# A change to a kernel

A Trainium2 kernel in raw Bass. Each change is traced through the code before it is run; then its result is given, and at the end why.

## The inputs

From the reference program:

~~~python
D_MODEL = 1024
BATCH = 1
SEQ = 512
DEPTH = 1
MEM_LEN = 256
FOX_HEADS = 8
FOX_HEAD_DIM = 64
DSA_HEADS = 8
DSA_HEAD_DIM = 64
IDX_HEADS = 8
IDX_DIM = 64
MEM_HEADS = 4
MEM_HEAD_DIM = 128
BRANCH_WIDTH = 512
N_BRANCHES = 3
D_FF = 2816
ROPE_THETA = 10000.0
Q_BLOCK = 128
TOPK_MAX = 256
EPS = 1e-6
SPLIT_SIZES = (
    BRANCH_WIDTH, BRANCH_WIDTH, BRANCH_WIDTH,
    FOX_HEADS,
    BRANCH_WIDTH, DSA_HEAD_DIM, DSA_HEAD_DIM,
    IDX_HEADS * IDX_DIM, IDX_DIM, IDX_HEADS,
    BRANCH_WIDTH,
    N_BRANCHES * D_MODEL,
)
SPLIT_POINTS = tuple(int(v) for v in np.cumsum(SPLIT_SIZES)[:-1])
D_IN = int(sum(SPLIT_SIZES))
D_MIX = D_MODEL
C_CONV = D_MIX // 2
C_POOL = D_MIX - C_CONV
CONV_HEADS = 8
CONV_WIDTH = 31
POOL_WINDOWS = (2, 4, 8, 16)
N_POOL_GROUPS = len(POOL_WINDOWS)
POOL_GROUP = C_POOL // N_POOL_GROUPS
D_IN_2 = 2 * C_CONV + C_POOL
D_FF_2 = ((8 * D_MODEL // 3 + 255) // 256) * 256
RMS_EPS = 1e-6
LN_EPS = 1e-5
_drawn_inputs = setup_inputs
def setup_inputs(seed=0):
    out = dict(first_inputs(seed))
    for name, value in second_inputs(seed + 1).items():
        if name != "x":
            out[name + "_2"] = value
    return out
def setup_inputs(seed=0):
    import zlib
    import numpy as np
    out = dict(_drawn_inputs(seed))
    spreads = {}
    factors = {'ffn1_norm': 4.72,
     'mix_norm': 4.511,
     'mem_norm': 8.0,
     'fox_q_norm': 8.0,
     'fox_k_norm': 8.0,
     'dsa_q_norm': 8.0,
     'dsa_k_norm': 8.0,
     'mem_q_norm': 8.0,
     'mem_k_norm': 8.0,
     'ffn2_norm': 6.614,
     'b_in_2': 38.186,
     'b_dw_2': 20.163,
     'ln_g_2': 84.683,
     'ln_b_2': 200.0,
     'g_mix_2': 8.0,
     's_pool_2': 8.0,
     'g_ffn_2': 8.0}
    for name, (base, spread) in spreads.items():
        noise = np.random.default_rng([zlib.crc32(name.encode()), seed]).standard_normal(out[name].shape)
        drawn = base * np.exp(spread * noise) if base else spread * noise
        out[name] = __import__('jax').numpy.asarray(drawn.astype(out[name].dtype))
    for name, factor in factors.items():
        out[name] = (out[name] * factor).astype(out[name].dtype)
    return out
~~~

## The kernel

This version passes the check below. Parts that the changes do not touch are left out, as marked.

~~~python
from contextlib import ExitStack
import numpy as np
import concourse.bass as bass
from concourse import mybir
ALU = mybir.AluOpType
ACT = mybir.ActivationFunctionType
F32 = mybir.dt.float32
F32R = mybir.dt.float32r
BF16 = mybir.dt.bfloat16
I32 = mybir.dt.int32
P = 128
D = 1024
S = 512
MEM = 256
DK = D // P
# ... lines 16 to 18 left out
HD = 64
MHEADS = 4
FF = 2816
FC = FF // P
QB = S // P
TOPK = min(256, S // 4)
TAPS = 31
# ... lines 26 to 35 left out
RING = 4
LEAD = 2
FIRST = ((0, slice(0, 2 * P)), (0, slice(2 * P, 4 * P)), (1, slice(0, 4 * P)), (0, slice(4 * P, 8 * P)),
         (1, slice(4 * P, 8 * P)))
# ... lines 40 to 42 left out
IN_STEPS = (["ik"] + ["fq"] * 4 + ["fk"] * 4 + ["iq", "mq", "iq", "dq"] + ["fv", "km", "vm", "dq"] * 3
            + ["fv", "km", "vm", "dk", "mq", "iq", "mq", "mq", "iq"])
GATES = 3 * DK
# ... lines 46 to 52 stand in the diff
U_IN = U_DN1 + N_DN
U_BR = U_IN + N_IN
U_WO = U_BR + N_BR
U_GU2 = U_WO + N_WO
U_DN2 = U_GU2 + N_GU
# ... lines 58 to 106 left out
def build(nc, T):
    ctx = ExitStack()
    with ctx:
        base = [16512]
        def at(name, shape, dt, offset=None):
            size = int(np.prod(shape[1:])) * 4
            if offset is None:
                offset = base[0]
                base[0] += size + (-size) % 32
            return nc.alloc_sbuf_tensor_at(name, shape, dt, offset=offset)
        raw_at = base[0]
        raw = at("raw_weights", [P, RING, DK * P], F32)
        wl = at("weights_low", [P, RING, DK * P], F32R, raw_at)
        wh = at("weights_high", [P, RING, DK * P], F32R)
        h = at("residual", [P, DK, S], F32)
        x_at = base[0]
        xh = at("input_high", [P, DK, S], F32R)
        xl = at("input_low", [P, DK, S], F32R)
        big = base[0]
        base[0] += 2 * FC * S * 4
        K2 = S * 4
        hid_a = at("hidden_first", [P, 12, S], F32, x_at + 4 * K2)
        hid_b = at("hidden_rest", [P, FC - 12, S], F32, big + 12 * K2)
        hl_a = at("hidden_low_first", [P, 12, S], F32R, x_at + 4 * K2)
        hl_b = at("hidden_low_rest", [P, FC - 12, S], F32R, big + 12 * K2)
        hh_a = at("hidden_high_first", [P, 4, S], F32R, x_at)
# ... lines 133 to 140 stand in the diff
        fv = at("fox_v", [P, QB, BW], F32, big + 5 * K2)
        fk = at("fox_k", [P, 4, S], F32, big + 9 * K2)
# ... lines 143 to 169 left out
        ident = at("identity", [P, P], F32)
        ones = at("ones", [P, P], F32)
# ... lines 172 to 177 stand in the diff
        psum_a = at("pool_sum_a", [P, PADW + S], F32, base[0])
        km = at("mem_k", [P, 4, MEM], F32)
        psum_b = at("pool_sum_b", [P, PADW + S], F32, base[0])
# ... lines 181 to 185 left out
        mx8 = at("top8", [P, 8], F32)
        stat = at("softmax_stats", [P, 3, 4], F32)
# ... lines 188 to 196 stand in the diff
        def v(name, c=0):
            o = VEC_COLS[name][0] + c
# ... lines 199 to 217 left out
        bank = [ctx.enter_context(nc.psum_tensor(f"bank{i}", [P, S], F32)) for i in range(8)]
        sems = {}
        def sem(name):
            if name not in sems:
                sems[name] = ctx.enter_context(nc.semaphore(name))
            return sems[name]
        raw_loaded = [sem(f"raw_loaded{i}") for i in range(RING)]
        high_done, low_done, unit_done = sem("high_done"), sem("low_done"), sem("unit_done")
# ... lines 226 to 281 left out
        GAIN = {"ffn1": "ffn1_norm", "ffn2": "ffn2_norm", "ffn3": "g_ffn_2"}
        def hidden(f):
            return hid_a[:, f, :] if f < 12 else hid_b[:, f - 12, :]
# ... lines 285 to 288 left out
        def before(name, count):
            return ("g1", "g2", "g3").index(name) * count
        def halves_of(tile):
            return tile.rearrange("p (a n) -> p a n", n=HALF)
# ... lines 293 to 354 left out
        def _(pool):
            def low_part(u, i=None):
                pool.wait_ge(high_done, u + 1 if i is None else i * RING + (u + 1))
                pool.tensor_tensor(wl[:, u % RING, :], raw[:, u % RING, :], wh[:, u % RING, :].bitcast(F32),
                                   ALU.subtract).then_inc(low_done, 1)
# ... lines 360 to 369 left out
            def add_square(total, square):
                pool.tensor_tensor(total, total, square, ALU.add).then_inc(sem("squares_added"), 1)
                added_up[0] += 1
                pool.wait_ge(sem("squares_added"), added_up[0])
            def add_squares(name):
                for m in range(1, POOL_SQUARES):
                    pool.wait_ge(sem("input_square"), fed(name, m))
# ... lines 377 to 401 stand in the diff
            gate_up_lows("g1", DVE_LOWS, U_GU1)
            low_parts(U_DN1, U_IN + 2)
            add_squares("mix")
            pool.wait_ge(sem("squares_totalled"), totalled("mix"))
            for j in range(2, len(IN_STEPS) + 2):
# ... lines 407 to 412 left out
                if IN_STEPS[i] in NORM:
                    k, n = upto_step(IN_STEPS, NORM, i), tokens(IN_STEPS[i])
                    pool.wait_ge(sem("in_square_high"), k)
                    pool.tensor_tensor(sq_low[k % 2][:, 0:n], sq_in[k % 2][:, 0:n], sq_high[k % 2][:, 0:n].bitcast(F32),
                                       ALU.subtract).then_inc(sem("in_square_low"), 1)
            for g in range(GATES):
# ... lines 419 to 423 left out
                pool.tensor_tensor(gate_slot(g), gate_slot(g), rstd[:, :], ALU.mult).then_inc(sem("gates_scaled"), 1)
# ... lines 425 to 450 left out
        def _(pe):
            def products(out, u, k, rh, rl, start, stop):
# ... lines 453 to 456 left out
            def project(u, out, rh, rl, low_at, n=S, inside=None, behind=None, low=low_done):
                pe.wait_ge(low, low_at)
                for k in range(DK):
                    mm = products(out, u, k, rh[:, k, 0:n], rl[:, k, 0:n], k == 0, k == DK - 1)
                    if k == DK - 1:
                        mm.then_inc(unit_done, 1)
                    if k == behind:
                        inside()
# ... lines 465 to 500 left out
            def sums(name):
# ... lines 502 to 514 left out
            def gate_up(name, feed, u0):
                pair_start(feed, u0, bank[0][:, :], bank[1][:, :])
                if feed == "ffn1":
                    project(u0 + 2, bank[2][:, :], xh, xl, len(FIRST) + 1, inside=lambda: sums(feed), behind=DK - 1,
                            low=sem("first_low"))
                    project(u0 + 3, bank[3][:, :], xh, xl, len(FIRST) + 2, inside=lambda: spread_factor(feed), behind=2,
                            low=sem("first_low"))
                else:
# ... lines 523 to 566 stand in the diff
                        spread_unit(u0 + 4 + c, hh_b[:, bass.ds(i * 4 + c, 1), :].rearrange("p a n -> p (a n)"),
                                    hl_a[:, bass.ds(i * 4 + (c + 4), 1), :].rearrange("p a n -> p (a n)"), i * 4 + (u0 + c + 5))
                for f in range(12, FC - 2):
                    pe.wait_ge(sem("ff_split"), before(name, FC) + f + 1)
                    spread_unit(u0 + f, hidden_high(f), hidden_low(f), u0 + f + 1)
                pe.wait_ge(sem("ff_split"), before(name, FC) + FC)
# ... lines 573 to 587 left out
            def stepped(fill):
                n_steps = len(IN_STEPS)
                for j in range(2, n_steps + FLUSH):
                    if j == 2:
                        pair_start("mix", U_IN, proj[0][:, :], proj[1][:, :])
                    if j < n_steps:
# ... lines 594 to 599 left out
                        project(U_IN + j, proj[j % 3][:, 0:n], rh, rl, U_IN + j + 1, n,
                                    inside=lambda: spread_factor("mix") if j == 2 else head_sums(j - 2),
                                    behind=1 if j == 2 or late_sums(j - 2) else None)
# ... lines 603 to 898 left out
        def _(act):
            def high(u, i=None):
                wait, trip = (lambda c: c) if i is None else (lambda c: i * 4 + c), u // RING + 1
                act.wait_ge(raw_loaded[u % RING], 16 * trip if i is None else i * 16 + 16 * trip)
                if u >= RING or i is not None:
                    act.wait_ge(unit_done, wait(u - RING + 1))
                act.copy(wh[:, u % RING, :], raw[:, u % RING, :]).then_inc(high_done, 1)
            def after(u, i=None):
                if u + LEAD < UNITS:
                    high(u + LEAD, i=i)
# ... lines 909 to 916 left out
            def feed_root(name, src, n=QB, count=D, bias=0):
                act.wait_ge(sem("norm_sum"), nth(name))
                act.activation(root[:, 0, 0:n], src[:, 0:n], ACT.Sqrt, bias=eps[:, bias:bias + 1], scale=1.0 / count
                               ).then_inc(sem("norm_root"), 1)
# ... lines 921 to 932 left out
            def stepped():
                n_steps = len(IN_STEPS)
                for j in range(n_steps + FLUSH):
# ... lines 936 to 953 left out
                    if 0 <= i < n_steps and IN_STEPS[i] in NORM:
# ... lines 955 to 957 left out
                        act.activation(norm_banks[k % 2][:, 0:n], norm_banks[k % 2][:, 0:n], ACT.Sqrt, bias=eps[:, 0:1],
                                       scale=float(heads(kind)) / P).then_inc(sem("in_rooted"), 1)
# ... lines 960 to 979 left out
                    if 0 <= i < n_steps and IN_STEPS[i] in ROPE:
# ... lines 981 to 987 left out
                        for to in range(0, HD if kind in ("dk", "ik") else P, half):
                            of = to + (half if to % HD == 0 else -half)
# ... lines 990 to 994 left out
                    for t, step in ((ki, 0), (kd, IN_STEPS.index("dk"))):
                        if j == step + 4:
                            act.wait_ge(sem("in_roped"), upto_step(IN_STEPS, ROPE, step))
                            act.dma_start(t[HD:P, :], t[0:HD, :]).then_inc(sem("shared_keys"), 16)
            def gate_up(name, feed_name, u0):
                def silu(c, at):
                    act.wait_ge(sem("ff_gate"), before(name, FC) + at)
# ... lines 1002 to 1054 stand in the diff
            def rotary_tables():
                act.wait_ge(sem("angles"), 1)
                act.activation(turns[:, :], ang[:, :], ACT.Abs).then_inc(sem("act_own"), 1)
                act.activation(sin[:, :], ang[:, :], ACT.Sin).then_inc(sem("sine"), 1)
                act.wait_ge(sem("act_own"), 1)
                act.activation(cos[:, :], turns[:, :], ACT.Sin, bias=eps[:, 2:3], scale=-1.0
                               ).then_inc(sem("sine"), 1)
            def down(name, u0, loads=(), between=None):
                for f in range(FC - 2):
                    after(u0 + f)
                    if f == 0:
                        act.wait_ge(unit_done, u0)
# ... lines 1067 to 1070 left out
                for dst, src, name in loads:
                    act.dma_start(dst, T[src]).then_inc(sem(name), 16)
# ... lines 1073 to 1185 left out
            def stack(c):
                act.wait_ge(sem("glu_done"), c + 1)
                for b in range(STACK // 2, STACK):
                    for s in range(STACK):
                        act.dma_start(stacked_part(c, b, s), glu_part(c, b)).then_inc(sem(f"stacked_high{c}"), 16)
# ... lines 1191 to 1260 left out
        def _(dve):
            owned = [0]
            def own(ins):
                owned[0] += 1
                ins.then_inc(sem("dve_own"), 1)
                dve.wait_ge(sem("dve_own"), owned[0])
            def low(name, gain, m):
# ... lines 1268 to 1293 left out
            def factor(name):
# ... lines 1295 to 1300 left out
                dve.tensor_copy(rstd[:, :], bank[5][:, :]).then_inc(sem(f"{name}_factor"), 1)
                dve.wait_ge(sem(f"{name}_factor"), 1)
            def feed(name, gain, gathered, u_last, share, parts=True, count=DK):
                for m in range(count):
                    if m < DK - 1:
                        dve.wait_ge(sem(f"{gathered}_gathered"), m + 1)
                    else:
                        dve.wait_ge(unit_done, u_last + 1)
# ... lines 1309 to 1315 left out
            def gate_up(name, feed_name, u0):
                def plain(c):
                    p = c % 2
                    dve.wait_ge(unit_done, u0 + 2 * c + 1)
                    dve.tensor_tensor(tiles[p][:, :], bank[2 * p][:, :], rstd[:, :], ALU.mult
                                      ).then_inc(sem("ff_gate"), 1)
# ... lines 1322 to 1410 stand in the diff
                    dve.tensor_tensor(hidden_low(f), hidden(f), hidden_high(f).bitcast(F32), ALU.subtract
                                      ).then_inc(sem("ff_split"), 1)
            def stepped():
                n_steps = len(IN_STEPS)
                for j in range(n_steps + FLUSH):
                    if j - MEM_STEP == 12:
                        inverse("mem", MEM // P)
                    if j < n_steps:
# ... lines 1419 to 1424 left out
                        dve.wait_ge(unit_done, U_IN + j + 1)
# ... lines 1426 to 1429 left out
                    if 0 <= i < n_steps and IN_STEPS[i] in TURN:
# ... lines 1431 to 1433 left out
                        src = bank[4 + k % 2][:, 0:n].rearrange("p (b f) -> p b f", f=P)
                        if kind in ("fv", "vm"):
                            dst = fv if kind == "fv" else vm
# ... lines 1437 to 1439 left out
                        else:
                            for b in range(QB):
                                ins = dve.tensor_tensor(forget[:, 0, b, :], src[:, b, 0:HEADS],
# ... lines 1443 to 1448 left out
                    if 0 <= i < n_steps and IN_STEPS[i] in NORM:
# ... lines 1450 to 1453 left out
                        gain = ({"f": "fox_", "d": "dsa_", "m": "mem_", "k": "mem_"}[kind[0]]
# ... lines 1455 to 1605 left out
            for m in range(DK):
# ... lines 1607 to 1611 left out
                for n in range(3):
                    ins = dve.tensor_tensor(tiles[n][:, :], bank[3 * (m % 2) + n][:, :], gate_slot(n * DK + m),
# ... lines 1614 to 1662 left out
            def taps():
                for c, count in DVE_TAPS.items():
                    for k in range(count):
# ... lines 1666 to 1668 left out
                        else:
                            ins = dve.scalar_tensor_tensor(out=conv[:, c, :] if k == count - 1 else total, in0=src,
# ... lines 1671 to 1742 left out
            def last_residual():
                dve.wait_ge(unit_done, UNITS)
# ... lines 1745 to 1759 left out
def column_units(w):
    n = w.shape[1] // P
    return w.reshape(DK, P, n, P).transpose(2, 1, 0, 3).reshape(n, P, DK * P)
def row_units(w):
    return w.reshape(-1, P, D)
# ... lines 1765 to 1771 stand in the diff
    return np.concatenate([pools.reshape(4, P, DK * P), row_units(w[:BW])])
def in_units(w, w_mem):
    sizes = (BW, BW, BW, HEADS, BW, HD, HD, BW, HD, HEADS, BW, 3 * D)
    fq, fk, fv, ff, dq, dk, dv, iq, ik, iw, mq, g = np.split(w, np.cumsum(sizes)[:-1], axis=1)
    pad = np.zeros((D, P - HD - 2 * HEADS), w.dtype)
    cols = {"ik": np.concatenate([ik, ff, iw, pad], axis=1), "dk": np.concatenate([dk, dv], axis=1),
# ... lines 1778 to 1854 left out
~~~

## The check

Each version is built for the chip and then run in the instruction-level simulator with its race detector on. The run must end, and the outputs must be finite and agree with the reference within bounds. A version can fail by a data race, a semaphore race, a deadlock, NaN or inf, wrong values, a read of memory that it has not written, or a refusal by the build. The simulator fills memory that was never written with NaN and refuses most reads of bytes that still belong to an earlier tile.

## Change 1, to the kernel above

~~~diff
--- before.py
+++ after.py
@@ -46,7 +46,7 @@
 PLAIN = 4
 MIXED = FC - PLAIN
 HALF = S // 2
-D_OF, E_OF, F_OF, G_OF, B21, B22, B11, B12 = range(8)
+ND_OF, E_OF, NF_OF, NG_OF, B21, B22, B11, B12 = range(8)
 N_GU, N_DN, N_IN, N_BR, N_WO, N_IN2, N_WO2 = 2 * FC, FC, len(IN_STEPS) + GATES, 12, 8, 12, 8
 U_GU1 = 0
 U_DN1 = U_GU1 + N_GU
@@ -133,8 +133,6 @@
         hh_b = at("hidden_high_mid", [P, 14, S], F32R, big + 22 * K2)
         hh_c = at("hidden_high_end", [P, 4, S], F32R, big + 39 * K2)
         xmix = [at(f"input_mixed{k}", [P, 7, S], F32R, big + o * K2) for k, o in enumerate((0, 22, 29, 36))]
-        sums = [at(f"weight_sum{e}", [P, S], F32, big + (7 + e) * K2) for e in range(3)]
-        sum_l = [at(f"weight_sum_low{e}", [P, S], F32R, big + (7 + e) * K2) for e in range(3)]
         sum_h = [at(f"weight_sum_high{e}", [P, S], F32R, big + o * K2) for e, o in enumerate((10, 11, 43))]
         fq = at("fox_q", [P, 4, S], F32, big)
         kd = at("dsa_k", [P, S], F32, big + 4 * K2)
@@ -172,6 +170,7 @@
         bd = at("ones_by_head", [P, P], F32)
         cmask = at("causal_mask", [P, S], F32)
         rstd = at("token_factor", [P, S], F32)
+        cos_at = base[0]
         sig = at("glu_gate", [P, 2, S], F32, base[0])
         cos = at("rope_cos", [P, S], F32)
         sin = at("rope_sin", [P, S], F32)
@@ -188,9 +187,13 @@
         root = at("token_root", [P, 2, QB], F32)
         t_at = base[0]
         tiles = [at(f"tile{i}", [P, S], F32) for i in range(9)]
-        xsum = [at("input_sums0", [P, 8, HALF], F32, big + 12 * K2), at("input_sums1", [P, 8, HALF], F32, t_at + 4 * K2)]
-        work = at("pair_work", [P, 2, 4, HALF], F32, t_at + 2 * K2)
-        sixth = at("pair_sixth", [P, 2, HALF], F32, t_at + 6 * K2)
+        xsum = [at("input_sums0", [P, 8, HALF], F32, big + 12 * K2), at("input_sums1", [P, 8, HALF], F32, t_at + 4 * K2),
+                at("input_sums2", [P, 8, HALF], F32, cos_at)]
+        copies = at("product_copies", [P, 2, 3, HALF], F32, t_at + 4 * K2)
+        sums = [at(f"weight_sum{e}", [P, S], F32, o) for e, o in enumerate((*(big + (7 + e) * K2 for e in range(3)), cos_at + 5 * K2))]
+        sum_l = [at(f"weight_sum_low{e}", [P, S], F32R, o)
+                 for e, o in enumerate((*(big + (7 + e) * K2 for e in range(3)), cos_at + 5 * K2))]
+        quarter_low = at("quarter_low", [P, S], F32R, cos_at + 4 * K2)
         ident_h = at("identity_half", [P, P], BF16)
         mask_h = at("causal_mask_half", [P, P], BF16, big + 28 * K2 + 1536)
         assert base[0] <= 229368, base[0]
@@ -377,25 +380,40 @@
                     add_square(tiles[0][:, :], tiles[m][:, :])
             def mixed_input_low(name, k):
                 pool.wait_ge(sem("xmix_high"), before(name, 4) + k + 1)
-                pool.tensor_tensor(xmix[k][:, :, HALF:], xsum[k % 2][:, 0:7, :], xmix[k][:, :, 0:HALF].bitcast(F32),
-                                   ALU.subtract).then_inc(sem("xmix_low_first"), 1)
+                pool.tensor_tensor(xmix[k][:, :, HALF:], xsum[k][:, 0:7, :], xmix[k][:, :, 0:HALF].bitcast(F32),
+                                   ALU.subtract).then_inc(sem("xmix_low_pool"), 1)
             def gate_up_lows(name, first, u0):
+                def pair_low(q, i=None):
+                    def at(n, step):
+                        return n if i is None else i * step + n
+                    up, gate = u0 + 2 * (PLAIN + q), u0 + 2 * (PLAIN + q) + 1
+                    pool.wait_ge(sem("sum_low"), before(name, 72) + at(4 * q + 3, 8))
+                    pool.wait_ge(high_done, at(gate + 1, 4))
+                    for u in (up, gate):
+                        w = slice(S, 2 * S)
+                        pool.tensor_tensor(wl[:, u % RING, w], raw[:, u % RING, w], wh[:, u % RING, w].bitcast(F32),
+                                           ALU.subtract).then_inc(low_done, 1)
+                def next_quarter(q, i=None):
+                    def at(n, step):
+                        return n if i is None else i * step + n
+                    u = u0 + 2 * (PLAIN + q)
+                    pool.wait_ge(high_done, at(u + 1, 4))
+                    if q:
+                        pool.wait_ge(sem("copied"), before(name, 3 * MIXED) + at(3 * q - 2, 6))
+                    pool.tensor_tensor(quarter_low[:, :], raw[:, u % RING, 0:S], wh[:, u % RING, 0:S].bitcast(F32),
+                                       ALU.subtract).then_inc(sem("quarter_low"), 1)
                 for u in range(first, u0 + 2 * PLAIN):
                     low_part(u)
-                    if u in (u0 + 4, u0 + 5):
+                    if u in (u0 + 5, u0 + 6):
                         mixed_input_low(name, u - u0 - 4)
-                with pool.Fori(0, MIXED // 2) as i:
+                next_quarter(0)
+                with pool.Fori(0, MIXED // 2 - 1) as i:
                     for c in range(2):
-                        u = u0 + 2 * (PLAIN + c)
-                        for e in range(2):
-                            pool.wait_ge(sem("sum_high"), before(name, 54) + i * 6 + (3 * c + e + 1))
-                            pool.wait_ge(sem("sums"), before(name, 72) + i * 8 + (4 * c + 2 * e + 2))
-                            pool.tensor_tensor(sum_l[e][:, :], sums[e][:, :], sum_h[e][:, :].bitcast(F32), ALU.subtract
-                                               ).then_inc(sem("sum_low"), 1)
-                        pool.wait_ge(high_done, i * 4 + (u + 2))
-                        for s in (u % RING, (u + 1) % RING):
-                            pool.tensor_tensor(wl[:, s, :], raw[:, s, :], wh[:, s, :].bitcast(F32), ALU.subtract
-                                               ).then_inc(low_done, 1)
+                        pair_low(c, i)
+                        next_quarter(c + 1, i)
+                pair_low(MIXED - 2)
+                next_quarter(MIXED - 1)
+                pair_low(MIXED - 1)
             pool.wait_ge(sem("first_low"), len(FIRST) + DVE_LOWS - 2)
             pool.sem_inc(low_done, DVE_LOWS)
             pool.wait_ge(sem("squares_totalled"), DK - 1)
@@ -523,44 +541,65 @@
                     project(u0 + 2, bank[2][:, :], xh, xl, u0 + 3, inside=lambda: spread_factor(feed), behind=1)
                     project(u0 + 3, bank[3][:, :], xh, xl, u0 + 4)
                 for c in range(2, PLAIN):
-                    pe.wait_ge(sem("ff_banks"), before(name, FC) + c - 1)
+                    pe.wait_ge(sem("ff_banks"), before(name, PLAIN) + c - 1)
                     for g in range(2):
-                        u = u0 + 2 * c + g
-                        project(u, bank[2 * (c % 2) + g][:, :], xh, xl, u + 1)
-                pe.wait_ge(sem("xmix_low_first"), before(name, 2) + 2)
-                pe.wait_ge(sem("xmix_low_last"), before(name, 2) + 2)
-                with pe.Fori(0, MIXED // 2) as i:
+                        u, last = u0 + 2 * c + g, (c, g) == (PLAIN - 1, 1)
+                        project(u, bank[2 * (c % 2) + g][:, :], xh, xl, u + 1, behind=4 if last else None,
+                                inside=lambda: first_product(name, u0 + 2 * PLAIN))
+                with pe.Fori(0, MIXED // 2 - 1) as i:
                     for c in range(2):
-                        pe.wait_ge(sem("ff_banks"), before(name, FC) + i * 2 + (c + PLAIN - 1))
-                        mixed_pair(name, i, c, u0 + 2 * (PLAIN + c))
-            def mixed_product(out, high, low, of):
+                        mixed_pair(name, c, u0 + 2 * (PLAIN + c), i)
+                mixed_pair(name, MIXED - 2, u0 + N_GU - 4)
+                mixed_pair(name, MIXED - 1, u0 + N_GU - 2)
+            def mixed_product(out, high, low, of, first=True):
                 for k in range(4):
                     w = slice(k * P, (k + 1) * P)
-                    pe.matmul(out, high[:, w], xmix[k][:, of, 0:HALF], start=k == 0, stop=False)
-                    pe.matmul(out, low[:, w], xmix[k][:, of, 0:HALF], start=False, stop=False)
-                    mm = pe.matmul(out, high[:, w], xmix[k][:, of, HALF:], start=False, stop=k == 3)
+                    pe.matmul(out, high[:, w], xmix[k][:, of, 0:HALF], start=first and k == 0, stop=False,
+                              skip_group_check=not first)
+                    pe.matmul(out, low[:, w], xmix[k][:, of, 0:HALF], start=False, stop=False, skip_group_check=not first)
+                    mm = pe.matmul(out, high[:, w], xmix[k][:, of, HALF:], start=False, stop=k == 3,
+                                   skip_group_check=not first)
                 return mm
-            def mixed_pair(name, i, c, u):
-                gate, up, b = u % RING, (u + 1) % RING, 4 - 4 * c
+            def first_product(name, up):
+                pe.wait_ge(sem("xmix_low_pool"), before(name, 2) + 2)
+                pe.wait_ge(sem("xmix_low"), before(name, 2) + 2)
+                pe.wait_ge(sem("ff_hidden"), before(name, FC) + PLAIN - 1)
+                pe.wait_ge(sem("quarter_low"), before(name, MIXED) + 1)
+                mixed_product(bank[0][:, 0:HALF], wh[:, up % RING, 0:S], quarter_low, B11).then_inc(sem("products"), 1)
+            def mixed_pair(name, p, u, i=None):
+                def at(n, step):
+                    return n if i is None else i * (2 * step) + n
+                up, gate, b = u % RING, (u + 1) % RING, 2 * (p % 2)
                 first, second = slice(0, HALF), slice(HALF, S)
-                pe.wait_ge(sem("sum_low"), before(name, 36) + i * 4 + (2 * c + 1))
-                mixed_product(bank[b + 1][:, first], sum_h[0], sum_l[0], G_OF).then_inc(sem("sums_read"), 1)
-                pe.wait_ge(sem("sum_low"), before(name, 36) + i * 4 + (2 * c + 2))
-                mixed_product(bank[b][:, second], sum_h[1], sum_l[1], E_OF).then_inc(sem("sums_read"), 1)
-                pe.wait_ge(sem("last_sum_low"), before(name, 18) + i * 2 + (c + 1))
-                mixed_product(bank[b + 2][:, second], sum_h[2], sum_l[2], B22).then_inc(sem("sums_read"), 1)
-                pe.wait_ge(low_done, i * 4 + (u + 1))
-                mixed_product(bank[b + 1][:, second], wh[:, gate, 0:S], wl[:, gate, 0:S], D_OF)
-                mixed_product(bank[b + 2][:, first], wh[:, gate, S:2 * S], wl[:, gate, S:2 * S], F_OF).then_inc(unit_done, 1)
-                pe.wait_ge(low_done, i * 4 + (u + 2))
-                mixed_product(bank[b][:, first], wh[:, up, 0:S], wl[:, up, 0:S], B11).then_inc(sem("six"), 1)
-                mixed_product(bank[b + 3][:, first], wh[:, up, S:2 * S], wl[:, up, S:2 * S], B21).then_inc(unit_done, 1)
+                chain, other, single = bank[b][:, first], bank[b + 1][:, second], bank[b + 1][:, first]
+                low_at, copied_at = before(name, 72), before(name, 3 * MIXED)
+                pe.wait_ge(sem("sum_low"), at(low_at + 4 * p + 1, 4))
+                pe.wait_ge(sem("copied"), at(copied_at + 3 * p + 1, 3))
+                mixed_product(chain, sum_h[1], sum_l[1], E_OF, first=False).then_inc(sem("products"), 1)
+                pe.wait_ge(sem("sum_low"), at(low_at + 4 * p + 2, 4))
+                mixed_product(other, sum_h[0], sum_l[0], NG_OF).then_inc(sem("products"), 1)
+                pe.wait_ge(low_done, at(u + 1, 2))
+                mixed_product(single, wh[:, up, S:2 * S], wl[:, up, S:2 * S], B21).then_inc(unit_done, 1)
+                pe.wait_ge(sem("sum_low"), at(low_at + 4 * p + 3, 4))
+                pe.wait_ge(sem("copied"), at(copied_at + 3 * p + 2, 3))
+                mixed_product(chain, wh[:, gate, 0:S], wl[:, gate, 0:S], ND_OF, first=False
+                              ).then_inc(sem("products"), 1)
+                if i is not None or p < MIXED - 1:
+                    pe.wait_ge(sem("quarter_low"), at(before(name, MIXED) + p + 2, 1))
+                    pe.wait_ge(sem("ff_hidden"), at(before(name, FC) + PLAIN + p, 1))
+                    mixed_product(bank[2 - b][:, first], wh[:, (u + 2) % RING, 0:S], quarter_low, B11
+                                  ).then_inc(sem("products"), 1)
+                pe.wait_ge(sem("sum_low"), at(low_at + 4 * p + 4, 4))
+                pe.wait_ge(sem("copied"), at(copied_at + 3 * p + 3, 3))
+                mixed_product(other, sum_h[2], sum_l[2 + p % 2], B22, first=False).then_inc(sem("products"), 1)
+                pe.wait_ge(low_done, at(u + 2, 2))
+                pe.wait_ge(sem("ff_gate"), at(before(name, FC) + PLAIN + p + 1, 1))
+                mixed_product(chain, wh[:, gate, S:2 * S], wl[:, gate, S:2 * S], NF_OF, first=False).then_inc(unit_done, 1)
             def down(name, u0):
-                pe.wait_ge(sem("ff_banks"), before(name, FC) + FC - 1)
                 for f in range(4):
                     pe.wait_ge(sem("ff_split"), before(name, FC) + f + 1)
                     spread_unit(u0 + f, hidden_high(f), hidden_low(f), u0 + f + 1,
-                                first=(4, 5, 6, 7, 0, 1, 2, 3) if f == 0 else (), held=(0, "ff_banks", before(name, FC) + FC))
+                                first=(4, 5, 6, 7, 0, 1, 2, 3) if f == 0 else (), held=(0, "ff_hidden", before(name, FC) + FC))
                 with pe.Fori(0, 2) as i:
                     for c in range(4):
                         pe.wait_ge(sem("ff_split"), before(name, FC) + i * 4 + (c + 5))
@@ -1002,53 +1041,73 @@
                     act.activation(tiles[c][:, :], tiles[c][:, :], ACT.Silu).then_inc(sem("ff_silu"), 1)
                 def mixed_input(k):
                     act.wait_ge(sem("xmix_made"), before(name, 4) + k + 1)
-                    act.copy(xmix[k][:, :, 0:HALF], xsum[k % 2][:, 0:7, :]).then_inc(sem("xmix_high"), 1)
-                def take_sixth(c, at):
-                    act.wait_ge(sem("six"), before(name, 18) + at)
-                    act.copy(sixth[:, c, :], bank[4 - 4 * c][:, 0:HALF]).then_inc(sem("sixth_out"), 1)
-                def sum_highs(q, i=None):
+                    act.copy(xmix[k][:, :, 0:HALF], xsum[k % 3][:, 0:7, :]).then_inc(sem("xmix_high"), 1)
+                def copy_product(dst, src, at):
+                    act.wait_ge(sem("products"), before(name, 5 * MIXED) + at)
+                    act.copy(dst, src).then_inc(sem("copied"), 1)
+                def sum_high(dst, src, at):
+                    act.wait_ge(sem("sums"), before(name, 72) + at)
+                    act.copy(dst, src).then_inc(sem("sum_high"), 1)
+                def silu_pair(p, i=None):
                     def at(n, step):
-                        return n if i is None else i * step + n
-                    u = u0 + 2 * (PLAIN + q)
-                    act.wait_ge(sem("sums"), before(name, 72) + at(4 * q + 1, 8))
-                    act.copy(sum_h[0][:, :], sums[0][:, :]).then_inc(sem("sum_high"), 1)
-                    high(u + 1, i=i)
-                    act.wait_ge(sem("sums"), before(name, 72) + at(4 * q + 2, 8))
-                    act.copy(sum_h[1][:, :], sums[1][:, :]).then_inc(sem("sum_high"), 1)
-                    act.wait_ge(sem("sums"), before(name, 72) + at(4 * q + 3, 8))
+                        return n if i is None else i * (2 * step) + n
+                    b = bank[2 * (p % 2)]
+                    act.wait_ge(unit_done, at(u0 + 2 * (PLAIN + p) + 2, 2))
+                    act.wait_ge(sem("ff_gate"), at(before(name, FC) + PLAIN + p + 1, 1))
+                    act.activation(b[:, :], b[:, :], ACT.Silu, scale=-1.0).then_inc(sem("ff_silu"), 1)
+                def frame(p, i=None):
+                    def at(n, step):
+                        return n if i is None else i * (2 * step) + n
+                    u, c, b = u0 + 2 * (PLAIN + p) + 2, p % 2, 2 * (p % 2)
+                    more = i is not None or p < MIXED - 1
+                    gate = (u + 1) % RING
                     high(u, i=i)
-                    act.wait_ge(sem("sums"), before(name, 72) + at(4 * q + 4, 8))
-                    act.copy(sum_h[2][:, :], sums[2][:, :]).then_inc(sem("sum_high"), 1)
-                for c in range(PLAIN):
-                    if c == 2 or (u0 and c < 2):
-                        after(u0 + 2 * c)
-                    if c == 0:
-                        feed_root(feed_name, bank[4])
-                        if u0:
-                            after(u0 + 1)
-                    silu(c % 2, c + 1)
-                    if c == 2 or (u0 and c == 1):
-                        after(u0 + 2 * c + 1)
-                    if c == 0:
-                        mixed_input(0)
-                        mixed_input(1)
-                    elif c < 3:
-                        mixed_input(c + 1)
-                    if c == 2:
-                        sum_highs(0)
-                sum_highs(1)
+                    if p >= 0:
+                        copy_product(copies[:, c, 1, :], bank[b][:, 0:HALF], at(5 * p + 2, 5))
+                        copy_product(copies[:, c, 2, :], bank[b + 1][:, HALF:S], at(5 * p + 3, 5))
+                    if more:
+                        act.wait_ge(raw_loaded[gate], at(16 * ((u + 1) // RING + 1), 8))
+                        act.wait_ge(unit_done, at(u + 1 - RING + 1, 2))
+                        act.copy(wh[:, gate, S:2 * S], raw[:, gate, S:2 * S]).then_inc(high_done, 1)
+                        sum_high(sum_h[0][:, :], sums[0][:, :], at(4 * p + 5, 4))
+                        sum_high(sum_h[1][:, :], sums[1][:, :], at(4 * p + 6, 4))
+                        sum_high(wh[:, gate, 0:S], raw[:, gate, 0:S], at(4 * p + 7, 4))
+                        if p >= 0:
+                            copy_product(copies[:, 1 - c, 0, :], bank[2 - b][:, 0:HALF], at(5 * p + 5, 5))
+                            act.wait_ge(sem("products"), before(name, 5 * MIXED) + at(5 * p + 6, 5))
+                        sum_high(sum_h[2][:, :], sums[2 + (p + 1) % 2][:, :], at(4 * p + 8, 4))
+                    else:
+                        high(u + 1)
+                if u0:
+                    after(u0)
+                feed_root(feed_name, bank[4])
+                if u0:
+                    after(u0 + 1)
+                mixed_input(0)
+                silu(0, 1)
+                if u0:
+                    after(u0 + 2)
+                    after(u0 + 3)
+                mixed_input(1)
+                mixed_input(2)
+                silu(1, 2)
+                after(u0 + 4)
+                after(u0 + 5)
+                mixed_input(3)
+                silu(0, 3)
+                frame(-1)
+                copy_product(copies[:, 0, 0, :], bank[0][:, 0:HALF], 1)
+                silu(1, 4)
                 with act.Fori(0, MIXED // 2 - 1) as i:
                     for c in range(2):
-                        take_sixth(c, i * 2 + (c + 1))
-                        silu(c, i * 2 + (PLAIN + c + 1))
-                        sum_highs(c + 2, i)
-                for c in range(2):
-                    take_sixth(c, MIXED - 1 + c)
-                    silu(c, FC - 1 + c)
-                    high(u0 + N_GU + c)
-                    if c == 0:
-                        for f in range(4):
-                            hidden_split(name, f)
+                        frame(c, i)
+                        silu_pair(c, i)
+                frame(MIXED - 2)
+                silu_pair(MIXED - 2)
+                frame(MIXED - 1)
+                for f in range(4):
+                    hidden_split(name, f)
+                silu_pair(MIXED - 1)
             def hidden_split(name, f):
                 act.wait_ge(sem("ff_hidden"), before(name, FC) + (PLAIN + f + 1 if f < MIXED else f - MIXED + 1))
                 act.copy(hidden_high(f), hidden(f)).then_inc(sem("ff_high"), 1)
@@ -1322,89 +1381,112 @@
                     dve.wait_ge(unit_done, u0 + 2 * c + 2)
                     dve.tensor_tensor(tiles[2 + p][:, :], bank[2 * p + 1][:, :], rstd[:, :], ALU.mult
                                       ).then_inc(sem("ff_banks"), 1)
+                def plain_hidden(c):
+                    p = c % 2
                     dve.wait_ge(sem("ff_silu"), before(name, FC) + c + 1)
-                    dve.wait_ge(sem("ff_banks"), before(name, FC) + c + 1)
+                    dve.wait_ge(sem("ff_banks"), before(name, PLAIN) + c + 1)
                     dve.tensor_tensor(hidden(MIXED + c), tiles[2 + p][:, :], tiles[p][:, :], ALU.mult
                                       ).then_inc(sem("ff_hidden"), 1)
                 def mixed_input(k):
-                    t, gain = xsum[k % 2], GAIN[feed_name]
-                    if k >= 2:
-                        dve.wait_ge(sem("xmix_low_first"), before(name, 2) + k - 1)
+                    t, gain, factors = xsum[k % 3], GAIN[feed_name], halves_of(bank[5][:, :])
+                    if k >= 3:
+                        dve.wait_ge(sem("xmix_low"), before(name, 2) + k - 2)
                     own(dve.scalar_tensor_tensor(out=t[:, B11:B12 + 1, :], in0=halves_of(h[:, k, :]), scalar=v(gain, k),
-                                                 in1=halves_of(rstd[:, :]), op0=ALU.mult, op1=ALU.mult))
+                                                 in1=factors, op0=ALU.mult, op1=ALU.mult))
                     own(dve.scalar_tensor_tensor(out=t[:, B21:B22 + 1, :], in0=halves_of(h[:, k + 4, :]), scalar=v(gain, k + 4),
-                                                 in1=halves_of(rstd[:, :]), op0=ALU.mult, op1=ALU.mult))
-                    own(dve.tensor_tensor(t[:, D_OF:G_OF + 1:G_OF - D_OF, :], t[:, B12:B12 + 1, :].to_broadcast([P, 2, HALF]),
-                                          t[:, B22:B11 + 1, :], ALU.subtract))
-                    own(dve.tensor_tensor(t[:, E_OF, :], t[:, D_OF, :], t[:, B11, :], ALU.subtract))
-                    dve.tensor_tensor(t[:, F_OF, :], t[:, B21, :], t[:, E_OF, :], ALU.add).then_inc(sem("xmix_made"), 1)
+                                                 in1=factors, op0=ALU.mult, op1=ALU.mult))
+                    own(dve.tensor_tensor(t[:, ND_OF:NG_OF + 1:NG_OF - ND_OF, :], t[:, B22:B11 + 1, :],
+                                          t[:, B12:B12 + 1, :].to_broadcast([P, 2, HALF]), ALU.subtract))
+                    own(dve.scalar_tensor_tensor(out=t[:, E_OF, :], in0=t[:, ND_OF, :], scalar=-1.0, in1=t[:, B11, :],
+                                                 op0=ALU.mult, op1=ALU.subtract))
+                    dve.scalar_tensor_tensor(out=t[:, NF_OF, :], in0=t[:, B21, :], scalar=-1.0, in1=t[:, E_OF, :],
+                                             op0=ALU.mult, op1=ALU.subtract).then_inc(sem("xmix_made"), 1)
                 def mixed_input_low(k):
                     dve.wait_ge(sem("xmix_high"), before(name, 4) + k + 1)
-                    dve.tensor_tensor(xmix[k][:, :, HALF:], xsum[k % 2][:, 0:7, :], xmix[k][:, :, 0:HALF].bitcast(F32),
-                                      ALU.subtract).then_inc(sem("xmix_low_last"), 1)
-                def weight_sums(q, i=None):
+                    dve.tensor_tensor(xmix[k][:, :, HALF:], xsum[k % 3][:, 0:7, :], xmix[k][:, :, 0:HALF].bitcast(F32),
+                                      ALU.subtract).then_inc(sem("xmix_low"), 1)
+                def finish(p, out, i=None):
                     def at(n, step):
-                        return n if i is None else i * step + n
-                    u = u0 + 2 * (PLAIN + q)
-                    gate, up = raw[:, u % RING, :], raw[:, (u + 1) % RING, :]
-                    dve.wait_ge(raw_loaded[u % RING], at(16 * (u // RING + 1), 16))
-                    if q:
-                        dve.wait_ge(sem("sums_read"), before(name, 54) + at(3 * q - 2, 6))
-                    dve.tensor_tensor(sums[0][:, :], gate[:, 0:S], gate[:, S:2 * S], ALU.add).then_inc(sem("sums"), 1)
-                    dve.wait_ge(raw_loaded[(u + 1) % RING], at(16 * ((u + 1) // RING + 1), 16))
-                    if q:
-                        dve.wait_ge(sem("sums_read"), before(name, 54) + at(3 * q - 1, 6))
-                    dve.wait_ge(sem("sums"), before(name, 72) + at(4 * q + 1, 8))
-                    dve.tensor_tensor(sums[1][:, :], sums[0][:, :], up[:, 0:S], ALU.add).then_inc(sem("sums"), 1)
-                    dve.tensor_tensor(gate[:, 0:S], gate[:, 0:S], up[:, 0:S], ALU.add).then_inc(sem("sums"), 1)
-                    if q:
-                        dve.wait_ge(sem("sums_read"), before(name, 54) + at(3 * q, 6))
-                    dve.wait_ge(sem("sums"), before(name, 72) + at(4 * q + 2, 8))
-                    dve.tensor_tensor(sums[2][:, :], sums[1][:, :], up[:, S:2 * S], ALU.add).then_inc(sem("sums"), 1)
-                    dve.wait_ge(sem("sum_high"), before(name, 54) + at(3 * q + 3, 6))
-                    dve.tensor_tensor(sum_l[2][:, :], sums[2][:, :], sum_h[2][:, :].bitcast(F32), ALU.subtract
-                                      ).then_inc(sem("last_sum_low"), 1)
-                def combine(p, out, i=None):
+                        return n if i is None else i * (2 * step) + n
+                    dve.wait_ge(sem("ff_silu"), at(before(name, FC) + PLAIN + p + 1, 1))
+                    dve.wait_ge(sem("ff_up"), at(before(name, MIXED) + p + 1, 1))
+                    dve.tensor_tensor(out, bank[2 * (p % 2)][:, :], tiles[p % 2][:, :], ALU.mult
+                                      ).then_inc(sem("ff_hidden"), 1)
+                def frame(p, i=None):
                     def at(n, step):
-                        return n if i is None else i * step + n
-                    c = p % 2
-                    b, w, gate = 4 - 4 * c, work[:, c, :, :], halves_of(tiles[c][:, :])
-                    dve.wait_ge(sem("sixth_out"), before(name, 18) + at(p + 1, 2))
-                    dve.tensor_tensor(w[:, 2, :], sixth[:, c, :], bank[b][:, HALF:S], ALU.add).then_inc(sem("partial"), 1)
-                    dve.wait_ge(sem("partial"), before(name, 36) + at(2 * p + 1, 4))
-                    dve.tensor_tensor(w[:, 1:4:2, :], w[:, 2:3, :].to_broadcast([P, 2, HALF]), halves_of(bank[b + 1][:, :]),
-                                      ALU.subtract).then_inc(sem("partial"), 1)
-                    dve.wait_ge(sem("partial"), before(name, 36) + at(2 * p + 2, 4))
-                    dve.tensor_tensor(gate[:, 0, :], bank[b + 2][:, 0:HALF], w[:, 3, :], ALU.subtract)
-                    dve.tensor_tensor(gate[:, 1, :], bank[b + 1][:, 0:HALF], w[:, 3, :], ALU.subtract
-                                      ).then_inc(sem("ff_gate"), 1)
-                    dve.tensor_tensor(w[:, 1, :], w[:, 1, :], bank[b + 2][:, HALF:S], ALU.add)
-                    dve.wait_ge(unit_done, at(u0 + 2 * (PLAIN + p) + 2, 4))
-                    dve.tensor_tensor(w[:, 0, :], sixth[:, c, :], bank[b + 3][:, 0:HALF], ALU.add).then_inc(sem("ff_banks"), 1)
-                    dve.wait_ge(sem("ff_silu"), before(name, FC) + at(PLAIN + p + 1, 2))
-                    dve.wait_ge(sem("ff_banks"), before(name, FC) + at(PLAIN + p + 1, 2))
-                    dve.tensor_tensor(out, gate, w[:, 0:2, :], ALU.mult).then_inc(sem("ff_hidden"), 1)
+                        return n if i is None else i * (2 * step) + n
+                    def sum_at(n):
+                        return at(before(name, 72) + n, 4)
+                    c, b, u = p % 2, 2 * (p % 2), u0 + 2 * (PLAIN + p) + 2
+                    more, now = i is not None or p < MIXED - 1, p >= 0
+                    up, gate, up_out = raw[:, u % RING, :], raw[:, (u + 1) % RING, :], tiles[c]
+                    s4, low4 = sums[2 + (p + 1) % 2], sum_l[2 + (p + 1) % 2]
+                    products, copied = before(name, 5 * MIXED), before(name, 3 * MIXED)
+                    if more:
+                        dve.wait_ge(raw_loaded[u % RING], at(16 * (u // RING + 1), 8))
+                        dve.wait_ge(raw_loaded[(u + 1) % RING], at(16 * ((u + 1) // RING + 1), 8))
+                        if now:
+                            dve.wait_ge(sem("products"), at(products + 5 * p + 3, 5))
+                        dve.tensor_tensor(sums[0][:, :], gate[:, 0:S], gate[:, S:2 * S], ALU.add).then_inc(sem("sums"), 1)
+                        dve.wait_ge(sem("sums"), sum_at(4 * p + 5))
+                        dve.tensor_tensor(sums[1][:, :], sums[0][:, :], up[:, 0:S], ALU.add).then_inc(sem("sums"), 1)
+                    if now:
+                        dve.wait_ge(unit_done, at(u0 + 2 * (PLAIN + p) + 1, 2))
+                        dve.wait_ge(sem("copied"), at(copied + 3 * p + 1, 3))
+                        dve.tensor_tensor(up_out[:, 0:HALF], bank[b + 1][:, 0:HALF], copies[:, c, 0, :], ALU.add)
+                    if more:
+                        dve.tensor_tensor(gate[:, 0:S], gate[:, 0:S], up[:, 0:S], ALU.add).then_inc(sem("sums"), 1)
+                    if now:
+                        dve.wait_ge(sem("products"), at(products + 5 * p + 4, 5))
+                        dve.wait_ge(sem("copied"), at(copied + 3 * p + 3, 3))
+                        dve.tensor_tensor(bank[b][:, HALF:S], bank[b][:, 0:HALF], copies[:, c, 2, :], ALU.add
+                                          ).then_inc(sem("ff_gate"), 1)
+                    if more:
+                        dve.wait_ge(sem("sums"), sum_at(4 * p + 6))
+                        dve.tensor_tensor(s4[:, :], sums[1][:, :], up[:, S:2 * S], ALU.add).then_inc(sem("sums"), 1)
+                        dve.wait_ge(sem("sum_high"), sum_at(4 * p + 6))
+                        dve.tensor_tensor(sum_l[1][:, :], sums[1][:, :], sum_h[1][:, :].bitcast(F32), ALU.subtract
+                                          ).then_inc(sem("sum_low"), 1)
+                        dve.tensor_tensor(sum_l[0][:, :], sums[0][:, :], sum_h[0][:, :].bitcast(F32), ALU.subtract
+                                          ).then_inc(sem("sum_low"), 1)
+                        dve.wait_ge(sem("sum_high"), sum_at(4 * p + 7))
+                        dve.tensor_tensor(wl[:, (u + 1) % RING, 0:S], gate[:, 0:S], wh[:, (u + 1) % RING, 0:S].bitcast(F32),
+                                          ALU.subtract).then_inc(sem("sum_low"), 1)
+                    if now:
+                        dve.wait_ge(sem("products"), at(products + 5 * p + (6 if more else 5), 5))
+                    if now:
+                        dve.tensor_tensor(up_out[:, HALF:S], bank[b + 1][:, HALF:S], copies[:, c, 1, :], ALU.add
+                                          ).then_inc(sem("ff_up"), 1)
+                    if more:
+                        dve.wait_ge(sem("sum_high"), sum_at(4 * p + 8))
+                        dve.tensor_tensor(low4[:, :], s4[:, :], sum_h[2][:, :].bitcast(F32), ALU.subtract
+                                          ).then_inc(sem("sum_low"), 1)
+                mixed_input(0)
                 plain(0)
-                mixed_input(0)
                 mixed_input(1)
+                plain_hidden(0)
+                mixed_input(2)
+                mixed_input_low(0)
                 plain(1)
-                mixed_input(2)
-                mixed_input_low(2)
                 mixed_input(3)
+                plain_hidden(1)
+                mixed_input_low(3)
                 plain(2)
-                mixed_input_low(3)
-                weight_sums(0)
+                plain_hidden(2)
+                frame(-1)
                 plain(3)
-                weight_sums(1)
+                plain_hidden(3)
                 for first, end, t in ((0, 6, hid_a), (6, MIXED // 2 - 1, hid_b)):
                     with dve.Fori(first, end) as i:
                         for c in range(2):
                             f = bass.ds(i * 2 + (c - 2 * first), 1)
-                            combine(c, t[:, f, :].rearrange("p a (b n) -> p (a b) n", n=HALF), i)
-                            weight_sums(c + 2, i)
-                combine(MIXED - 2, halves_of(hidden(MIXED - 2)))
+                            frame(c, i)
+                            finish(c, t[:, f, :].rearrange("p a n -> p (a n)"), i)
+                frame(MIXED - 2)
+                finish(MIXED - 2, hidden(MIXED - 2))
+                frame(MIXED - 1)
                 split_hidden(name, 0, 4)
-                combine(MIXED - 1, halves_of(hidden(MIXED - 1)))
+                finish(MIXED - 1, hidden(MIXED - 1))
             def split_hidden(name, first, end):
                 for f in range(first, end):
                     dve.wait_ge(sem("ff_high"), before(name, FC) + f + 1)
@@ -1765,7 +1847,8 @@
 def gate_up_units(gate, up):
     order = [*range(MIXED, FC), *range(MIXED)]
     g, u = column_units(gate)[order], column_units(up)[order]
-    return np.stack([g, u], axis=1).reshape(-1, P, DK * P)
+    plain = np.stack([g[:PLAIN], u[:PLAIN]], axis=1)
+    return np.concatenate([plain, np.stack([u[PLAIN:], g[PLAIN:]], axis=1)]).reshape(-1, P, DK * P)
 def mixed_units(w):
     b = w.reshape(DK, P, DK, P).transpose(0, 2, 1, 3)
     pools = np.stack([b[k, m] for k, m in POOL_HALF]).reshape(4, DK, P, P).transpose(0, 2, 1, 3)
~~~

### Trace

1. Hunks in order.
- Constants: `D/F/G_OF` become `ND/NF/NG_OF`, indices unchanged.
- Layout: `xsum[2]` at `cos_at`, `copies` at `t_at + 4*K2`, `quarter_low` at `cos_at + 4*K2`, and a fourth `sums`/`sum_l` at `cos_at + 5*K2`. `work` and `sixth` go.
- Pool: `xmix_low_pool`, `quarter_low`, and half-width lows counted in `low_done`.
- PE: `first_product` and a new `mixed_pair` on banks 0-3. Products accumulate through `first=False`.
- Act: `copy_product` (`copied`), `sum_high`, and `silu_pair` in PSUM with scale -1.
- DVE: `frame` and `finish`, `ff_up`, and factors read from `bank[5]`.
- `down`: waits on `ff_hidden` instead of `ff_banks`.
- Host: mixed pairs are ordered up, then gate.

2. Semaphore totals per gate_up, with MIXED = 18. `sums`, `sum_high` and `sum_low` each rise 4 per frame for p = -1..16, giving 72, which matches `before(name, 72)`. `products`: 1 from `first_product`, 4 per pair, and 17 early B11 products, so 1+72+17 = 90 = 5*MIXED. `copied`: 1+36+17 = 54 = 3*MIXED. `quarter_low` reaches 18, `ff_up` 18, `ff_gate` 22, and `ff_banks` 4, matching `before(name, PLAIN)`. The bases agree.

3. Loop offsets. In trip i, c = 0 the Act frame has u = u0+10. `at(16*((u + 1)//RING + 1), 8)` adds 16 per trip and `unit_done` adds 4, matching four units per trip. Trip 7, c = 1 is p = 15, and the tail handles p = 16 and 17. The numbers join.

4. Does PE at p = 0 deadlock? It wants `sum_low` 1 and `copied` 1. Frame(-1) gives four `sum_low`, and Act copies after `products` 1. `first_product` wants `ff_hidden` 3, which comes from `plain_hidden(2)` before DVE's `frame(-1)`, and `quarter_low` 1, which needs only `high_done`. In `frame(0)` on DVE, `products` 3 precedes new sums, and PE reaches NG from sums already made. `silu_pair(p)` waits for `unit_done` of gate p; PE there needs `ff_gate` from DVE's frame p, which needs `products` 5p+4 and `copied` 3p+3. Act gives the latter before the sums. No cycle appears in the printed lines.

5. Can `quarter_low` be overwritten while it is being read? For q = 1 Pool waits `copied` 1, which follows `products` 1, the completion of B11 for pair 0. For q = 2 it waits for 4, the copy taken after `products` 5. That closes reuse in every trip.

6. Can raw be released too early? `pair_low` waits `sum_low` 4q+3. DVE issues that subtraction after its reads of `up[:, S:2*S]` and `gate[:, 0:S]`, and the Trainium skill's VectorE page says the next op does not start until the pipe empties. Pool itself made the up quarter beforehand. The loader lines are left out.

7. Shared bytes. `copies` covers tiles 4-6, under `xsum[1]`. Its first write waits `products` 1, and PE had waited `xmix_low_pool` 2, so Pool's read of `xsum[1]` is over. `xsum[0]` ends at big+16*K2, while plain hidden tiles 18-21 start at big+18*K2. Apart from `psum_b`, the tensors beyond `km` at `cos_at + 4*K2` are in left-out lines. No growth of `base[0]` is printed.

8. Operands. `mixed_input` reads h from SBUF and factors from PSUM, one PSUM input. `bank[5]` is next written, in printed code, by `down`, long after. DVE and Act write PSUM as F32. Legal.

9. Algebra. Take s1 = g1+g2, s2 = s1+u1, s4 = s2+u2. The chain becomes u1·B11 + s2·E + (g1+u1)·ND + g2·NF = -gate in the first half, so `scale=-1.0` fits. The gate's second half is the chain before NF plus s1·NG, taken from `copies[..., 2]`. The up second half is `bank[b+1][:, HALF:S]` plus `copies[..., 1]` (u1·B11 + s2·E). It therefore needs that bank half to hold s1·NG + s4·B22. The signs are sound if both products really accumulate.

10. Do they accumulate? At p = 0, b = 0. `other = bank[b + 1][:, second]` is columns 256-511 of bank 1, and `single = bank[b + 1][:, first]` is columns 0-255 of the same bank. PE issues, in order:
- `mixed_product(other, sum_h[0], sum_l[0], NG_OF)`: `start` true at k = 0, and columns 256-511 end with written bits set.
- `mixed_product(single, ..., B21)`: default `first=True`, so `start` is true at k = 0.
- `mixed_product(other, sum_h[2], sum_l[2 + p % 2], B22, first=False)`: no start at all.

The Trainium skill's PSUM page says a starting matmul clears the bits of the whole 2 KiB bank over the quadrants written, not only its own columns. All 128 partitions are written, so the B21 start clears the bits of columns 256-511 and leaves their data. The first B22 matmul then finds clear bits and overwrites. s1·NG is lost, and the later B22 matmuls add to that.

11. Could something set those bits again between the two? The products in between go to `chain` (bank 0) and `bank[2]` of the next pair. Act's copy and DVE's writes never change bits. `skip_group_check=not first` only passes a flag about checking. Nothing restores them. p = 1 does the same in bank 3, and so do a middle p = 8 (bank 1) and the last p = 17 (bank 3).

12. Does the chain suffer too? Bank b starts only at B11. E, ND and NF follow without a start, and no other start touches bank b before NF. The chain is sound. `copies[..., 2]` also holds the right s1·NG, because the data survives the clear.

13. Effect: `up_out[:, HALF:S]` becomes the B22 product plus U2, without s1·NG, for tokens 256-511 of all 18 mixed tiles in all three feed-forwards. These are finite numbers and an error of full product size.

14. Bank sharing in time. Act reads `bank[b + 1][:, HALF:S]` after `products` 5p+3, while PE may write `single` in the same bank after waiting only `low_done`. DVE's read of `bank[b + 1][:, 0:HALF]` waits `unit_done` and `copied` 3p+1, so it may meet Act's copy, or B22. The bytes are disjoint, but the same skill page names such overlaps collisions by bank and quadrant. Whether disjoint columns are reported here is not settled by the printed lines.

15. Weighing. The counts, the reuse of buffers and the signs hold. The lost s1·NG happens on every schedule and follows directly from three quoted lines. The bank overlap in step 14 is the rival, since a report of it would come before the comparison, but it needs bank-wide detection of disjoint columns. The forecast is finite but wrong output.

Verdict before the run: it gives wrong values (chance of passing: 22 in 100).

### Result

The version failed with a data race.

~~~text
PsumBankConflict: PSUM bank conflict (core 0): Activation READ(bank1) and the earlier PE WRITE(bank1) both use PSUM bank 1, partitions 0-31, and nothing orders them: the earlier instruction is PE instruction #255 and engine Activation is only synchronized with PE instructions through #243.
Prior Instruction I-1349 :  PE Matmult out=[dt.float32@bank1_set:[[512, 128], [1, 256]]] in=[dt.float32r@input_mixed3_65_set+2304:[[3584, 128], [1, 256]], dt.float32r@weights_high_51_set+896:[[4096, 128], [1, 128]]] start_tensor_calc=False stop_tensor_calc=True tile_size=(128, 128) tile_position=(0, 0)  update:S[unit_done]++1
Current Instruction I-8667 : ACT TensorCopy wait:S[products]>=R[Activation_tmp_8664] out=[dt.float32@product_copies_131_set+512:[[1536, 128], [1, 256]]] in=[dt.float32@bank1_set+256:[[512, 128], [1, 256]]]  update:S[copied]++1
~~~

## Trying a fix

Step 14 found it: PE #255 is the last B21 matmul in `bank1`, while Act's `products` wait reaches only #243, the NG product. B21 needs the third copy's wait and B22 needs `ff_gate`, covering DVE's read. Step 10's lost sum needs B21 without start.

~~~diff
--- before.py
+++ after.py
@@ -580,5 +580,6 @@
                 mixed_product(other, sum_h[0], sum_l[0], NG_OF).then_inc(sem("products"), 1)
                 pe.wait_ge(low_done, at(u + 1, 2))
-                mixed_product(single, wh[:, up, S:2 * S], wl[:, up, S:2 * S], B21).then_inc(unit_done, 1)
+                pe.wait_ge(sem("copied"), at(copied_at + 3 * p + 3, 3))
+                mixed_product(single, wh[:, up, S:2 * S], wl[:, up, S:2 * S], B21, first=False).then_inc(unit_done, 1)
                 pe.wait_ge(sem("sum_low"), at(low_at + 4 * p + 3, 4))
                 pe.wait_ge(sem("copied"), at(copied_at + 3 * p + 2, 3))
@@ -591,8 +592,7 @@
                                   ).then_inc(sem("products"), 1)
                 pe.wait_ge(sem("sum_low"), at(low_at + 4 * p + 4, 4))
-                pe.wait_ge(sem("copied"), at(copied_at + 3 * p + 3, 3))
+                pe.wait_ge(sem("ff_gate"), at(before(name, FC) + PLAIN + p + 1, 1))
                 mixed_product(other, sum_h[2], sum_l[2 + p % 2], B22, first=False).then_inc(sem("products"), 1)
                 pe.wait_ge(low_done, at(u + 2, 2))
-                pe.wait_ge(sem("ff_gate"), at(before(name, FC) + PLAIN + p + 1, 1))
                 mixed_product(chain, wh[:, gate, S:2 * S], wl[:, gate, S:2 * S], NF_OF, first=False).then_inc(unit_done, 1)
             def down(name, u0):
~~~

NG's start now serves the whole bank; B21 overwrites clear bits and B22 adds to NG. Act's copy, B21, DVE's read and B22 follow one another through `copied`, `unit_done` and `ff_gate`. DVE reaches `ff_gate` after ND without needing B22, so the moved wait closes no cycle, and no count or space changes. The main risk is a second fault hidden in left-out lines, such as the loader or the tensors under `cos_at`. Chance of passing: 77 in 100.

The patched version passed the check.

The run confirms that the bank conflict is gone and the values agree; the patched version was not run on a chip. The patch cures the conflict and keeps the change. It gives up B21's overlap with Act's NG copy. ND, which comes after B21 in PE's order, now follows that copy too, and B22 now follows the sum that raises `ff_gate`. `ff_gate` covers more than DVE's first-half read, since it also follows the `bank[b]` sum. No run tested either wait or `first=False` alone.

## Why change 1 failed

The rule goes by bank and quadrant, not by columns, as the Trainium skill's PSUM page states: two engines' accesses to one bank and quadrant need an order even when their bytes are disjoint. A chip could be harmed too whenever they overlap in time, with error 1004 and wrong data.

Before the change, `take_sixth` waited for `six`, raised by the last product written to that bank in the pair.

The trace in hindsight. Step 14 named the exact pair but left it open, and step 15 ranked it below wrong values. The missing order could be read from the code: `low_done` for the up unit rests on `sum_low` 4q+3 and `high_done`, and nothing there rests on `copied` 3p+3. A conflict met in pair 0 precedes any comparison of outputs.

Steps 10 to 13, on the cleared written bits of `other`, follow from the PSUM page, but no run confirms them alone: the first run stopped earlier, and the patched version no longer starts B21 afresh.

Step 6 rested the release of `raw` on the DVE drain, though the VectorE page adds that an instruction which is not held starts earlier; that sentence does not establish the claim.

To carry over. When a change puts two products in the two halves of one PSUM bank, check that every access to one half is ordered, one way or the other, against every access to the other half by a different engine where the quadrants are the same, and that the second product's start does not clear bits the first still needs.
